# A change to a kernel

A Trainium2 kernel in raw Bass. Each change is traced through the code before it is run; then its result is given, and at the end why.

## The inputs

From the reference program:

~~~python
D_MODEL = 1024
BATCH = 1
SEQ = 512
DEPTH = 1
CHUNK = 64
N_META = 16
PAD = CHUNK - N_META
A_KDIM = 128
A_HEADS = D_MODEL // A_KDIM
A_FDIM = A_HEADS * A_KDIM
A_WIDTH = D_MODEL // 2
A_VDIM = A_WIDTH // A_HEADS
POOL_WINDOWS = (2, 4, 8, 16)
B_GROUPS = 4
B_WIDTH = D_MODEL // 2
B_GDIM = B_WIDTH // B_GROUPS
N_BRANCH = 2
SPLITS = (A_FDIM, 2 * A_FDIM, 2 * A_FDIM + A_WIDTH, 2 * A_FDIM + 2 * A_WIDTH,
          2 * A_FDIM + 2 * A_WIDTH + B_WIDTH, 2 * A_FDIM + 2 * A_WIDTH + B_WIDTH + D_MODEL)
IN_COLS = 2 * A_FDIM + 2 * A_WIDTH + B_WIDTH + N_BRANCH * D_MODEL
D_FF = ((8 * D_MODEL // 3 + 127) // 128) * 128
CONV_W = 3
EPS = 1e-6
DEPTH_2 = 2
HEAD_DIM = 64
N_Q_HEADS = 12
N_KV_HEADS_A = 4
N_MEM_HEADS = 4
N_MEM = 256
MIX_WIDTH = (N_Q_HEADS + N_MEM_HEADS) * HEAD_DIM
W_IN_A = (N_Q_HEADS + 2 * N_KV_HEADS_A + N_MEM_HEADS) * HEAD_DIM
W_IN_B = (3 * N_Q_HEADS + N_MEM_HEADS) * HEAD_DIM
WINDOW = 128
BLOCK = 128
GRID_W = 64
NA_ROWS_MAX = 8
NA_COLS = 16
def setup_inputs(seed=0):
    out = dict(first_inputs(seed))
    for name, value in second_inputs(seed + 1).items():
        if name != "x":
            out[name + "_2"] = value
    return out
def setup_inputs(seed=0):
    import zlib
    import numpy as np
    out = dict(_drawn_inputs(seed))
    spreads = {}
    factors = {'b_f': 8.0,
     'head_norm_g': 2.733,
     'conv_b': 8.0,
     'norm_mix_2': 6.479,
     'norm_ffn_2': 2.726,
     'norm_mem_2': 8.0,
     'norm_final_2': 2.875,
     'sink_a_2': 4.831}
    for name, (base, spread) in spreads.items():
        noise = np.random.default_rng([zlib.crc32(name.encode()), seed]).standard_normal(out[name].shape)
        drawn = base * np.exp(spread * noise) if base else spread * noise
        out[name] = __import__('jax').numpy.asarray(drawn.astype(out[name].dtype))
    for name, factor in factors.items():
        out[name] = (out[name] * factor).astype(out[name].dtype)
    return out
~~~

## The kernel

This version passes the check below. Parts that the changes do not touch are left out, as marked.

~~~python
from contextlib import ExitStack
import concourse.bass as bass
from concourse import mybir
from concourse.alu_op_type import AluOpType as ALU
ACT = mybir.ActivationFunctionType
AX = mybir.AxisListType
F32 = mybir.dt.float32
F32R = mybir.dt.float32r
U8 = mybir.dt.uint8
P = 128
D = 1024
KD = D // P
SEQ = 512
META = 16
T1 = META + SEQ
HALF = T1 // 2
CONV = SEQ + 4
QLO = T1 - CONV
EPS = 1e-6
HEADS = D // P
KEYS = META + SEQ // 2
# ... lines 22 to 24 left out
CHUNKS = SEQ // P
# ... lines 26 to 32 left out
QH = 12
KVA = 4
MH = 4
AH = QH + MH
NMEM = 256
# ... lines 38 to 42 left out
UNIT = KD * P
def columns():
    at, n = {}, 0
# ... lines 46 to 48 left out
        at[name] = n
# ... lines 50 to 53 left out
    at, n = {}, 0
    for name, width in (("ident", P), ("ones", P), ("eps", 1), ("slopes", QH), ("pair_ones", P), ("restart", T1),
                        ("first_counts", 64)):
        at[name] = n
# ... lines 58 to 60 left out
def build(nc, t):
    pc, cc = columns(), constant_columns()
    ctx = ExitStack()
    with ctx:
        def sem(name):
            return ctx.enter_context(nc.semaphore(name))
        fixed = [(nc.sbuf_usable_end - nc.sbuf_bytes_remaining + 31) // 32 * 32]
        def sb(at, name, shape, dt=F32):
            size = 1 if dt == U8 else 4
            for n in shape[1:]:
                size *= n
            x = nc.alloc_sbuf_tensor_at(name, shape, dt, offset=at[0])
            at[0] += (size + 31) // 32 * 32
            return x
        par = sb(fixed, "par", [P, pc["all"]])
# ... lines 76 to 80 left out
        stat = sb(fixed, "stat", [P, 13, 6])
# ... lines 82 to 89 left out
        H = sb(fixed, "H", [P, KD, T1])
        z_hi = sb(fixed, "z_hi", [P, KD, T1], F32R)
        z_lo = sb(fixed, "z_lo", [P, KD, T1], F32R)
        region = fixed[0]
        at = [region]
        qf = sb(at, "qf", [P, 2 * HEADS, T1])
# ... lines 96 to 99 left out
        V = sb(at, "V", [P, CHUNKS, WIDTH])
        V0 = sb(at, "V0", [META, WIDTH])
# ... lines 102 to 112 stand in the diff
        rstd = sb(at, "rstd", [P, T1])
        sig = sb(at, "sig", [P, T1])
        row_scale = rstd
# ... lines 116 to 118 left out
        at = [scratch + 5 * 4 * T1]
        zt = [sb(at, f"zt{i}", [P, T1]) for i in range(2)]
        ta = sb(at, "ta", [P, T1])
        tb = sb(at, "tb", [P, T1])
        at = [region + 2 * HEADS * 4 * T1]
        mix_hi = sb(at, "mix_hi", [P, KD, T1], F32R)
        mix_lo = sb(at, "mix_lo", [P, KD, T1], F32R)
        at = [region]
# ... lines 127 to 137 left out
        at = [k_lo_unused]
# ... lines 139 to 146 left out
        at = [scratch + 5 * 4 * T1]
# ... lines 148 to 157 left out
        at = [region]
# ... lines 159 to 172 left out
        at = [fixed[0] - 2 * 4 * KD * T1]
        ls_third = sb(at, "ls2", [P, 4, 3 * P])
        last_bias = sb(at, "bias2", [P, 3 * NMEM])
        bias = [(first_bias, sb([(spare_bias, early_con)[l]], f"bias1_{l}", [P, 3 * NMEM]), last_bias)
# ... lines 177 to 181 left out
        at = [scratch]
# ... lines 183 to 199 left out
        ps = [ctx.enter_context(nc.psum_tensor(f"ps{i}", [P, 2, 512], F32)) for i in range(4)]
        def out528(i):
            return ps[i][:, :, 0:HALF]
        def out516(i):
            return ps[i][:, :, 0:CONV // 2]
        def late(x):
            return x[:, QLO:T1]
        def two(x):
            return x.rearrange("p (b n) -> p b n", b=2)
        masks = all_masks[:, 0:LEVELS * P].rearrange("p (g l b) -> p g l b", g=2, l=LEVELS)
        meta_mask = all_masks[0:META, LEVELS * P + 2:]
        ident = con[:, cc["ident"]:cc["ident"] + P]
# ... lines 212 to 215 left out
        def vec(name, i=0):
            return par[:, bass.ds(pc[name] + i, 1)]
# ... lines 218 to 235 left out
        def last_keys():
            return chunked(kk[:, KEYS:], 2)[:, :, ::-1]
        def chunked(x, n):
            return x.rearrange("p (c t) -> p c t", c=n)
        x_loaded = [sem(f"x_loaded{c}") for c in range(CHUNKS)]
        ident_loaded, meta_loaded, par_loaded = sem("ident_loaded"), sem("meta_loaded"), sem("par_loaded")
        const_loaded, late_loaded = sem("const_loaded"), sem("late")
        w_loaded = [sem("w_loaded0"), sem("w_loaded1")]
        hi_done = sem("hi_done")
# ... lines 245 to 256 stand in the diff
        mx = stage("mx", "clear", "ln", "scan", "sub", "exp", "mul_r", "mul_l", "k", "kd_sub", "kd_exp", "log_k", "less", "qe_exp",
                   "qe", "turn", "score_read", "kdt", "meta", "states", "vh", "o", "o_read")
        oas = stage("oa", "sq", "inv", "scaled", "z", "hi", "lo", "last_lo", "pin_lo", "sum")
        brs = stage("br", "sig", "a", "mixed", "hi", "lo")
# ... lines 261 to 267 left out
        def rounds(prefix, *counts, start={}):
            sems = stage(prefix, *counts[0])
            base, out = {n: start.get(n, 0) for n in sems}, []
            for c in counts:
                out.append(Round(sems, dict(base)))
# ... lines 273 to 280 stand in the diff
        n2, norm_a0, norm_f0, norm_a1, norm_f1 = rounds("late", late_counts, twice, late_counts,
                                                             {**late_counts, "z": KD}, late_counts)
        norm_a, norm_f = (norm_a0, norm_a1), (norm_f0, norm_f1)
        fin_x = sem("fin_x")
        ffn_counts = {"conv": 6 * FH, "sig": 2 * FH, "si": 2 * FH, "g": 2 * FH, "hi": 2 * FH, "lo": 2 * FH}
        f1, *ffn2 = rounds("ffn", ffn_counts, {**ffn_counts, "conv": 0}, {**ffn_counts, "conv": 0})
        masks_ready = sem("masks_ready")
        mem_loaded, mem_step, mem_turned = sem("mem_loaded"), sem("mem_step"), sem("mem_turned")
        mem_hi, mem_lo = sem("mem_hi"), sem("mem_lo")
        mem_keys, mem_values = sem("mem_keys"), sem("mem_values")
        att_counts = {"mk_hi": 1, "mk_lo": 1, "scaled": 10, "q_hi": 10, "q_lo": 10, "va": 1, "vd": 1, "v23": 1, "s": 4 * AH, "ls": 4 * AH, "neg": AH, "exp": 4 * AH, "t": 4 * AH,
# ... lines 292 to 296 left out
        ones_set = sem("ones_set")
        rpb_loaded = [sem(f"rpb_loaded{i}") for i in range(3)]
        att_loaded, out_sent = sem("att_loaded"), sem("out_sent")
# ... lines 300 to 311 left out
        UNITS, WIDTHS = {}, []
        for name, count, width in STREAM:
            UNITS[name] = len(WIDTHS)
            WIDTHS += [width] * count
        FREED, so_far = {}, (0, 0)
# ... lines 317 to 328 left out
        def shaped(tokens, x):
            return two(x[:, 0:CONV]) if tokens == CONV else x[:, 0:tokens]
        def z_tile(x, k, tokens):
            return late(x[:, k, :]) if tokens == CONV else x[:, k, 0:tokens]
# ... lines 333 to 337 left out
        def turned_blocks(x):
            return ((blocked(x)[:, 1:], slice(0, 7)), (blocked(x)[:, 0:1], slice(7, 8)))
# ... lines 340 to 349 stand in the diff
            return ps[2 + k % 4 // 2][:, k % 2, k // 4 * NMEM:(k // 4 + 1) * NMEM]
        def ls(r, b):
# ... lines 352 to 370 left out
        HALF_SEQ, DONE = SEQ // 2, (KD - 1) * P
# ... lines 372 to 384 left out
        def head_steps(eng, step, first=0):
# ... lines 386 to 409 left out
        def cols(w, c0, kt=KD, k0=0, width=P):
            return w[k0 * P:(k0 + kt) * P, bass.ds(c0, width)].rearrange("(k p) c -> p k c", p=P)
        def turn_of(level):
            return level + 1 if level <= 3 else level + 3
        @block.sync
# ... lines 415 to 430 stand in the diff
                load(n + 2 * h + 2, 0, cols(w_in, h * P + P))
                load(n + 2 * h + 3, 1, cols(w_in, h * P + (D + P)))
            sp.dma_start(mask_rows[:, :], t["level_masks"]).then_inc(late_loaded, 16)
            sp.dma_start(pool_w[:, :, :], t["w_pool"][0].rearrange("g c d -> c g d")).then_inc(late_loaded, 16)
            for i in range(4):
                load(UNITS["v"] + i, i % 2, cols(w_in, 2 * D, 2, 2 * i, 512), 2, 512)
            for first, c0 in ((0, 2 * D + 2 * WIDTH), (4, 2 * D + WIDTH)):
                with sp.Fori(0, 2) as i:
                    n = UNITS["pinog"] + first + 2 * i
                    load(n, 0, cols(w_in, i * (2 * P) + c0))
# ... lines 441 to 451 left out
            def ffn(tag, w_up, w_down):
                for b, half in enumerate("ab"):
                    if tag == "" and b == 1:
                        sp.wait_ge(used, UNITS["up_a"] + 2)
# ... lines 456 to 513 left out
            for c in range(CHUNKS):
                sp.wait_ge(last[("out_dve", "out_pool")[c % 2]], c // 2 + 1)
                sp.wait_ge(last["out_act"], c + 1)
                sp.dma_start(t["out"][0, c * P:(c + 1) * P, :], out_rows[:, c, :]).then_inc(out_sent, 16)
            sp.wait_ge(out_sent, 16 * CHUNKS)
        @block.gpsimd
        def _(pool):
            for s, count in ((lo_done, 2), (used, 2), (ps_free[0], 1), (ps_free[1], 1), (mx["scan"], 1),
                             (mx["turn"], 1), (mx["score_read"], 2), (mx["o"], 1), (mx["o_read"], 1),
                             (brs["mixed"], 2), (brs["lo"], 2), (f1["lo"], 1)):
# ... lines 524 to 536 stand in the diff
            pool.memset(pool_b[:, :], 0.0).then_inc(pools["step"], 1)
            steps = 3
            for g, w in enumerate(WINDOWS):
                pool.wait_ge(ps_free[g % 2], FREED["pinog"][g % 2] + 2 + g // 2)
# ... lines 541 to 592 left out
            for l in range(2):
# ... lines 594 to 596 left out
                def biases(h, g, r):
# ... lines 598 to 603 left out
                    else:
# ... lines 605 to 612 left out
                        x.then_inc(s["bias"], 1)
                biases(0, 0, 0)
                biases(1, 0, 1)
                pool.wait_ge(used, UNITS[f"out{l}"] + 2)
# ... lines 617 to 620 left out
            for half in range(2):
                c = 2 * half + 1
                pool.wait_ge(last["inv"], 6 * half + 6)
                done = (DONE, 4 * P)[half]
# ... lines 625 to 627 left out
        def _(act):
            def split_hi(n, s, width=UNIT):
                act.wait_ge(w_loaded[s], (n - s) * 8 + 16)
                act.wait_ge(used, n + 1)
                act.activation(w_hi[s][:, 0:width], raw[s][:, 0:width], ACT.Copy).then_inc(hi_done, 1)
            act.preload_act_table_set("sqrt_and_others")
            act.wait_ge(n1["clear"], 1)
            act.wait_ge(meta_loaded, 16)
            act.activation(meta_square[:, :], meta_rows[:, :], ACT.Square, accum_out=stat[0:META, 6, 0:1])\
# ... lines 637 to 669 stand in the diff
                act.wait_ge(*s.at("inv", 1))
                act.activation(stat[0:width, 1, 0:n], stat[0:width, 0, 0:n], ACT.Sqrt).then_inc(s["root"], 1)
            def late_root(s, tokens):
                n, width = pieces(tokens)
                act.wait_ge(*s.at("inv", 1))
                act.activation(stat[0:width, 1, 0:n], stat[0:width, 0, 0:n], ACT.Sqrt).then_inc(s["root"], 1)
            def late_scale(s, tokens, into=row_scale):
                act.wait_ge(*s.at("wide", 1))
                act.activation(shaped(tokens, into), psv(tokens, 3), ACT.Copy).then_inc(s["copied"], 1)
            n = UNITS["qf"]
            def qf_step(h):
                split_hi(n + 2 * h + 2, 0)
                act.wait_ge(used, n + 2 * h + 3)
                act.activation(two(late(sig)), out516(0), ACT.Sigmoid).then_inc(qs["sig"], 1)
                split_hi(n + 2 * h + 3, 1)
# ... lines 685 to 692 stand in the diff
                               bias=lbc[:, 0, h:h + 1]).then_inc(mx["ln"], 1)
            def log_keys(h):
                act.wait_ge(mx["sub"], LEVELS * h)
                act.wait_ge(mx["k"], h + 1)
                act.activation(B[:, 0:KEYS], kk[:, 0:KEYS], ACT.Ln, bias=tiny[:, :])
                act.activation(chunked(B[:, KEYS:], 2), last_keys(), ACT.Ln, bias=tiny[:, :]).then_inc(mx["log_k"], 1)
            n = UNITS["v"]
            act.preload_act_table_set("natural_log_exp_and_others")
            act.wait_ge(lb_step, 3)
            act.activation(lbc[:, 2:4, :], lbc[:, 0:2, :], ACT.Exp).then_inc(lb_step, 1)
# ... lines 703 to 708 stand in the diff
            split_hi(n + 4, 0)
            act.wait_ge(used, n + 6)
            act.activation(V0[:, :], ps[1][0:META, 0, :], ACT.Copy).then_inc(ps_free[1], 1)
            act.activation(V[:, 0:2, :], ps[2][:, :, :], ACT.Copy).then_inc(vs["act"], 1)
            split_hi(n + 5, 1)
            n = UNITS["pinog"]
            with act.Fori(0, 2) as i:
                for s in range(2):
                    split_hi(n + 2 * i + s + 2, s)
                    act.wait_ge(used, n + 2 * i + s + 3)
                    act.activation(two(pin[:, 2 * i + s, PADC:]), out528(s), ACT.Copy).then_inc(ps_free[s], 1)
# ... lines 720 to 729 left out
            for j in range(4):
# ... lines 731 to 734 left out
                act.wait_ge(used, n + j + 7)
# ... lines 736 to 784 left out
            def squared(p):
# ... lines 786 to 815 left out
            def residual_squares(name, tokens, sems, g=None, g2=None, order=None):
                n, freed = UNITS[name], FREED[name]
                def one(m, s, width):
                    if sems:
                        act.wait_ge(ps_free[s], freed[s] + 2 + m // 2)
                        hi, x, square = z_tile(z_hi, m, tokens), h_tile(tokens, m), sq[s][:, 0:tokens]
                        if order:
                            z, x = (ur, vr)[s][:, 0:tokens], natural(x)
                            if m >= 2:
                                act.wait_ge(*sems.at("z_lo", m - 1))
                            for to, blocks in turned_blocks(z):
                                done = act.activation(to, x[:, blocks], ACT.Identity, scale=g(m))
                            done.then_inc(sems["z"], 1)
                            act.wait_ge(*sems.at("z", m + 1))
                            act.activation(hi, z, ACT.Copy).then_inc(sems["z_hi"], 1)
                            for to, blocks in turned_blocks(square):
                                done = act.activation(to, x[:, blocks], ACT.Square)
                            done.then_inc(sems["sq"], 1)
                        else:
                            if g:
                                act.activation(hi, x, ACT.Identity, scale=g(m)).then_inc(sems["z_hi"], 1)
                            act.activation(square, x, ACT.Square).then_inc(sems["sq"], 1)
                        if g2:
                            act.activation((ur, vr)[s][:, 0:tokens], x, ACT.Square, scale=g2(m))\
                               .then_inc(sems["sq"], 1)
# ... lines 841 to 894 left out
            def last_squares():
# ... lines 896 to 917 left out
                for half in range(2):
# ... lines 919 to 927 left out
                    for i in range(2):
                        c = 2 * half + i
                        if c == 3:
                            act.activation(out_rows[:, c, 4 * P:DONE], out_rows[:, c, 4 * P:DONE], ACT.Identity,
                                           scale=last_scale(c))
# ... lines 933 to 973 left out
            def layer(l):
                n, freed = UNITS[f"qk{l}"], FREED[f"qk{l}"]
                queries, keys, s = 6, (2, 6)[l], atts[l]
                def rounded_heads(m):
# ... lines 978 to 983 left out
                    if l and (m < queries or m >= queries + keys):
                        for to, of in TURNED:
                            done = act.activation(hi[:, :, to], tile[:, :, of], ACT.Copy)
                    else:
                        done = act.activation(hi, tile, ACT.Copy)
# ... lines 989 to 1023 left out
                def exps(h, r, memory, blocks):
                    for b in blocks:
                        lo, width = span(memory, b, l)
                        act.activation(ls(r, b)[:, lo:lo + width], ls(r, b)[:, lo:lo + width], ACT.Exp,
                                       bias=neg_max[r][:, b:b + 1])\
# ... lines 1029 to 1037 left out
                def step(h, r, n_, g):
# ... lines 1039 to 1044 left out
                    if mid:
                        act.wait_ge(*s.at("neg", h))
                        if l == 0 and not memory:
                            act.activation(sink_exp[(r + 2) % 3][:, :], neg_max[(r + 2) % 3][:, :], ACT.Exp,
                                           bias=vec("sink", h - 1))
# ... lines 1050 to 1080 left out
        def _(dve):
            def split_lo(n, s, width=UNIT):
                dve.wait_ge(hi_done, n + 1)
                dve.tensor_tensor(w_lo[s][:, 0:width], raw[s][:, 0:width], w_hi[s][:, 0:width].bitcast(F32),
                                  ALU.subtract).then_inc(lo_done, 1)
# ... lines 1086 to 1140 stand in the diff
            dve.tensor_tensor(lbc[:, 2, :], lb0, lb1, ALU.max).then_inc(lb_step, 1)
            dve.wait_ge(lb_step, 1)
            dve.tensor_tensor(lbc[:, 0, :], lb0, lbc[:, 2, :], ALU.subtract).then_inc(lb_step, 1)
            dve.tensor_tensor(lbc[:, 1, :], lb1, lbc[:, 2, :], ALU.subtract).then_inc(lb_step, 1)
            def norm_inverse(s, tokens):
                n, width = pieces(tokens)
                v, root, y, yy, f, better = (stat[0:width, i, 0:n] for i in range(6))
                dve.wait_ge(*s.at("sum", 1))
                dve.tensor_scalar(v, ps[2][0:width, 0, 0:n], 1.0 / D, EPS, ALU.mult, ALU.add).then_inc(s["inv"], 1)
                dve.wait_ge(*s.at("root", 1))
                dve.reciprocal(y, root).then_inc(s["inv"], 1)
                dve.wait_ge(*s.at("inv", 2))
                dve.tensor_tensor(yy, y, y, ALU.mult).then_inc(s["inv"], 1)
                dve.wait_ge(*s.at("inv", 3))
                dve.tensor_tensor(f, yy, v, ALU.mult).then_inc(s["inv"], 1)
                dve.wait_ge(*s.at("inv", 4))
                dve.tensor_scalar(f, f, -0.5, 1.5, ALU.mult, ALU.add).then_inc(s["inv"], 1)
                dve.wait_ge(*s.at("inv", 5))
                dve.tensor_tensor(better, y, f, ALU.mult).then_inc(s["inv"], 1)
                dve.wait_ge(*s.at("wide", 1))
# ... lines 1161 to 1165 left out
            def late_inverse(s, tokens, row=0, done=1, roots=1):
                n, width = pieces(tokens)
                v, root, y, yy, f, better = (stat[0:width, row + i, 0:n] for i in range(6))
                dve.wait_ge(*s.at("root", roots))
                dve.reciprocal(y, root).then_inc(s["inv"], 1)
                dve.wait_ge(*s.at("inv", done + 1))
                dve.tensor_tensor(yy, y, y, ALU.mult).then_inc(s["inv"], 1)
                dve.wait_ge(*s.at("inv", done + 2))
                dve.tensor_tensor(f, yy, v, ALU.mult).then_inc(s["inv"], 1)
                dve.wait_ge(*s.at("inv", done + 3))
                dve.tensor_scalar(f, f, -0.5, 1.5, ALU.mult, ALU.add).then_inc(s["inv"], 1)
# ... lines 1177 to 1183 stand in the diff
                split_lo(n + 2 * h + 3, 1)
            def scan(h):
                dve.wait_ge(mx["ln"], h + 1)
                dve.tensor_tensor_scan(A[:, :], restart, lf[:, :], 0.0, ALU.mult, ALU.add).then_inc(mx["scan"], 1)
            def keys(h):
# ... lines 1189 to 1191 left out
                dve.tensor_scalar(kk[:, 0:KEYS], qf[:, 2 * h + 1, 0:KEYS], lbc[:, 2, h:h + 1], lbc[:, 1, h:h + 1],
# ... lines 1193 to 1195 left out
            def less_decay(h):
                dve.wait_ge(mx["scan"], h + 2)
                dve.wait_ge(mx["log_k"], h + 1)
                dve.tensor_tensor(B[:, :], B[:, :], A[:, :], ALU.subtract).then_inc(mx["less"], 1)
# ... lines 1200 to 1274 left out
            def head(h):
# ... lines 1276 to 1307 left out
                for g in range(2):
                    pair = slice(g * 2 * P, (g + 1) * 2 * P)
# ... lines 1310 to 1402 left out
                    dve.wait_ge(*sems.at("sq", done + 1))
# ... lines 1404 to 1413 left out
                            dve.wait_ge(*sems.at("z_hi", m + 1))
                            if order_out:
                                dve.tensor_tensor(lo, (ur, vr)[s][:, 0:tokens], hi, ALU.subtract)\
                                   .then_inc(sems["z_lo"], 1)
                            else:
                                dve.scalar_tensor_tensor(lo, h_tile(tokens, m), g(m), hi, ALU.mult, ALU.subtract)\
                                   .then_inc(sems["z_lo"], 1)
# ... lines 1421 to 1451 left out
                    dve.tensor_tensor(stat[:, 11, 0:4], stat[:, 5, 0:4], stat[:, 5, 0:4], ALU.mult).then_inc(s["inv"], 1)
# ... lines 1453 to 1508 left out
                    dve.tensor_tensor(tile, tile, ps[1][:, half, 0:HALF_SEQ], ALU.add).then_inc(last["add"], 1)
# ... lines 1510 to 1516 left out
                    dve.tensor_scalar(v.rearrange("p (b o) -> p b o", o=1), ps[0][:, :, half:half + 1], 1.0 / D, EPS, ALU.mult, ALU.add).then_inc(last["inv"], 1)
# ... lines 1518 to 1520 left out
                    dve.tensor_tensor(yy, y, y, ALU.mult).then_inc(last["inv"], 1)
                    dve.wait_ge(last["inv"], done + 3)
                    dve.tensor_tensor(f, yy, v, ALU.mult).then_inc(last["inv"], 1)
                    dve.wait_ge(last["inv"], done + 4)
                    dve.tensor_scalar(f, f, -0.5, 1.5, ALU.mult, ALU.add).then_inc(last["inv"], 1)
                    dve.wait_ge(last["inv"], done + 5)
                    dve.tensor_tensor(better, y, f, ALU.mult).then_inc(last["inv"], 1)
# ... lines 1528 to 1601 left out
            def layer(l):
# ... lines 1603 to 1605 left out
                def scaled(m):
                    s_, pair = m % 2, m // 2
# ... lines 1608 to 1612 left out
                def rest_heads(m):
# ... lines 1614 to 1621 left out
                    if l and (m < first_key or m >= first_key + keys):
                        for to, of in TURNED:
                            done = dve.tensor_tensor(lo[:, :, to], tile[:, :, of], hi[:, :, to].bitcast(F32), ALU.subtract)
                    else:
                        done = dve.tensor_tensor(lo, tile, hi.bitcast(F32), ALU.subtract)
# ... lines 1627 to 1701 left out
                def step(h, r, n_, g):
                    banded, front, back, done = n_ < QH, n_ < AH, 2 <= n_ < AH + 2, n_ >= 3
# ... lines 1704 to 1714 left out
                    if done:
                        y = chunked(y_bank(r), 4)
                        sums, total = y[:, :, HD:VS], row_sum[r][:, :].rearrange("p (c o) -> p c o", o=1)
                        factor = rsum[r][:, :].rearrange("p (c o) -> p c o", o=1)
# ... lines 1719 to 1750 left out
                for half in range((1, 2)[l]):
                    count, width = ((2, KVA * HD), (4, 384))[l]
                    final = half == (0, 1)[l]
                    for i in range(count):
                        m = count * half + i
                        first = 8 * i // count
# ... lines 1757 to 1779 left out
        def _(pe):
# ... lines 1781 to 1794 left out
            def outs528(i):
                return [(ps[i][:, b, 0:HALF], b * HALF, HALF) for b in range(2)]
# ... lines 1797 to 1805 stand in the diff
                            outs = outs_of(s)
                        else:
                            outs = outs528(s) if tokens == T1 else [(ps[s][:, 0, 0:tokens], 0, tokens)]
                        if tile_ready:
                            pe.wait_ge(lo_done, n + 2 * i + s + 3)
                            for k in range(kt):
                                if s == 0:
                                    tile_ready(k)
                                x = products(s, k, 0, hi[:, k, :], lo[:, k, :], outs, k == 0, k == kt - 1)
                                if in_unit and s == 1 and k == 3:
                                    in_unit()
                        else:
                            pe.wait_ge(hi_done, n + 2 * i + s + 1)
                            for k in range(kt):
                                rounded(s, k, 0, hi[:, k, :], lo[:, k, :], outs, k == 0)
                            pe.wait_ge(lo_done, n + 2 * i + s + 3)
                            for k in range(kt):
                                x = rest(s, k, 0, hi[:, k, :], outs, k == kt - 1)
                        x.then_inc(used, 1)
                        if after_unit and tile_ready and s == 0:
                            after_unit()
                if tile_ready:
# ... lines 1828 to 1879 stand in the diff
                pe.wait_ge(*s.at("acc", KD + 1))
# ... lines 1881 to 1884 left out
            def norm_spread(s, tokens, row=5, done=6, bank=0):
                n, width = pieces(tokens)
                pe.wait_ge(*s.at("inv", done))
                for c in range(n):
                    b, lo = divmod(c * width, CONV // 2) if tokens == CONV else (bank, c * width)
# ... lines 1890 to 1905 stand in the diff
                pe.wait_ge(lo_done, n + i + 3)
                s = i % 2
                def value_products(into):
                    for kk_ in range(2):
                        k = 2 * i + kk_
                        for zz, ww, a, b in ((z_hi, w_hi, k == 0, False), (z_lo, w_hi, False, False),
                                             (z_hi, w_lo, False, k == KD - 1)):
# ... lines 1913 to 1919 left out
                value_products([(ps[1], 0, 0)]).then_inc(used, 1)
# ... lines 1921 to 2394 left out
    par = np.zeros((P, pc["all"]), np.float32)
# ... lines 2396 to 2436 left out
~~~

## The check

Each version is built for the chip and then run in the instruction-level simulator with its race detector on. The run must end, and the outputs must be finite and agree with the reference within bounds. A version can fail by a data race, a semaphore race, a deadlock, NaN or inf, wrong values, a read of memory that it has not written, or a refusal by the build. The simulator fills memory that was never written with NaN and refuses most reads of bytes that still belong to an earlier tile.

## Change 1, to the kernel above

~~~diff
--- before.py
+++ after.py
@@ -102,11 +102,13 @@
         scratch = at[0]
         at = [first_rows]
         x_rows = sb(at, "x_rows", [P, CHUNKS, D])
-        z_rows = sb(at, "z_rows", [P, CHUNKS, D])
+        zx_hi = sb(at, "zx_hi", [P, KD, T1], F32R)
+        zx_lo = sb(at, "zx_lo", [P, KD, T1], F32R)
         z_meta = sb(at, "z_meta", [P, KD, META])
         meta_rows = sb(at, "meta_rows", [META, D])
         meta_square = sb(at, "meta_square", [META, D])
         assert at[0] <= scratch
+        x_square, x_product = sb([scratch], "x_square", [P, D]), sb([scratch + 4 * D], "x_product", [P, D])
         at = [scratch]
         sq = [sb(at, f"sq{i}", [P, T1]) for i in range(2)]
         acc = sb(at, "acc", [P, T1])
@@ -245,12 +247,12 @@
         lo_done = sem("lo_done")
         used = sem("used")
         ps_free = [sem(f"ps_free{i}") for i in range(2)]
-        x_turned, meta_turned = sem("x_turned"), sem("meta_turned")
-        x_copied, meta_copied = sem("x_copied"), sem("meta_copied")
+        meta_turned, meta_copied = sem("meta_turned"), sem("meta_copied")
+        x_copied = {"act": sem("x_copied_act"), "dve": sem("x_copied_dve")}
         lb_step = sem("lb_step")
         def stage(prefix, *names):
             return {n: sem(f"{prefix}_{n}") for n in names}
-        qs = stage("qf", "sig")
+        qs = stage("qf", "sig", "q", "f_sig")
         og_sig = sem("og_sig")
         vs = stage("v", "act", "dve", "exchange", "backward")
         pools = stage("pool", "step", "ready", "sum", "free")
@@ -273,8 +275,9 @@
                 for n in sems:
                     base[n] += c[n]
             return out
-        n1 = stage("first", "clear", "sq", "inv", "root", "rows_pool", "rows_act", "rows_dve", "meta_wide", "meta_z",
-                   "turned", "hi", "lo")
+        n1 = stage("first", "clear", "sq", "sq_last", "inv", "root", "meta_z", "turned", "hi", "lo", "wide", "factor", "scaled",
+                   "scaled_hi", "scaled_lo")
+        RAW_HEADS = 3
         late_counts = {"z": 0, "z_hi": KD, "z_lo": KD, "sq": KD, "acc": KD + 1, "sum": 1, "root": 1, "inv": 6, "wide": 1,
                        "copied": 1}
         twice = {**late_counts, "sq": 2 * KD, "acc": 2 * KD + 2, "root": 2, "inv": 15, "wide": 2}
@@ -340,10 +343,12 @@
         def banks(i):
             return (ps[1][:, 1, :], ps[2][:, 0, :], ps[2][:, 1, :])[i % 3]
         def z_bank(k):
-            i, b = ((1, 0), (1, 1), (2, 0), (2, 1), (3, 0), (3, 1), (1, 0), (1, 1))[k]
+            i, b = ((2, 0), (2, 1), (3, 0), (3, 1), (1, 0), (1, 1), (2, 0), (2, 1))[k]
             return ps[i][:, b, :]
-        def x_bank(c):
-            return ps[(0, 2, 3, 2)[c]]
+        COPIES = {"act": (0, 1, 4, 7), "dve": (5, 2, 3, 6)}
+        def x_copies(k):
+            who = "act" if k in COPIES["act"] else "dve"
+            return x_copied[who], COPIES[who].index(k) + 1
         def first_scale(column, rows=P):
             return stat[0:rows, 5, column:column + 1]
         def turned_memory(k):
@@ -415,16 +420,17 @@
         def _(sp):
             sp.dma_start(con[:, 0:P], t["constants"][:, 0:P]).then_inc(ident_loaded, 16)
             sp.dma_start(meta_rows[:, :], t["meta_tokens"]).then_inc(meta_loaded, 16)
-            for c in range(CHUNKS):
-                sp.dma_start(x_rows[:, c, :], t["x"][0, c * P:(c + 1) * P, :]).then_inc(x_loaded[c], 16)
-            sp.dma_start(par[:, :], t["parameters"]).then_inc(par_loaded, 16)
             def load(n, s, src, kt=KD, width=P):
                 sp.wait_ge(lo_done, n + 1)
                 sp.dma_start(raw[s][:, 0:kt * width].rearrange("p (k c) -> p k c", k=kt), src)\
                   .then_inc(w_loaded[s], 16)
             w_in = t["w_in"][0]
             n = UNITS["qf"]
-            load(n, 0, cols(w_in, 0))
+            for c in range(CHUNKS):
+                sp.dma_start(x_rows[:, c, :], t["x"][0, c * P:(c + 1) * P, :]).then_inc(x_loaded[c], 16)
+                if c == 0:
+                    load(n, 0, cols(w_in, 0))
+                    sp.dma_start(par[:, :], t["parameters"]).then_inc(par_loaded, 16)
             load(n + 1, 1, cols(w_in, D))
             sp.dma_start(con[:, P:], t["constants"][:, P:]).then_inc(const_loaded, 16)
             with sp.Fori(0, HEADS - 1) as h:
@@ -524,13 +530,15 @@
                 pool.nop().then_inc(s, count)
             for name, count in ATT_START.items():
                 pool.nop().then_inc(atts[0][name], count)
-            for c in range(3):
-                lo = 0 if c < 2 else D // 2
-                if c != 1:
-                    pool.wait_ge(n1["inv"], (6, 0, 12)[c])
-                pool.tensor_scalar(z_rows[:, c, lo:], x_rows[:, c, lo:], first_scale(c + 1), 1.0, ALU.mult, ALU.mult)\
-                    .then_inc(n1["rows_pool"], 1)
+            pool.wait_ge(n1["factor"], 2)
+            pool.wait_ge(meta_copied, 1)
+            for k in range(KD):
+                pool.wait_ge(*x_copies(k))
+                if k >= 2:
+                    pool.wait_ge(n1["scaled_lo"], k - 1)
+                pool.tensor_tensor(zt[k % 2][:, :], H[:, k, :], row_scale[:, :], ALU.mult).then_inc(n1["scaled"], 1)
             pool.wait_ge(const_loaded, 16)
+            pool.wait_ge(used, UNITS["qf"] + 2 * RAW_HEADS + 2)
             pool.memset(pin[:, :, 0:PADC], 0.0).then_inc(pools["step"], 1)
             pool.wait_ge(masks_ready, 1)
             pool.memset(pool_a[:, :], 0.0).then_inc(pools["step"], 1)
@@ -637,33 +645,37 @@
                .then_inc(n1["sq"], 1)
             def row_squares(c):
                 act.wait_ge(x_loaded[c], 16)
-                act.activation(z_rows[:, c, :], x_rows[:, c, :], ACT.Square, accum_out=stat[:, 6, c + 1:c + 2])\
+                act.activation(x_square[:, :], x_rows[:, c, :], ACT.Square, accum_out=stat[:, 6, c + 1:c + 2])\
                    .then_inc(n1["sq"], 1)
-            def row_root(first, count, done):
-                act.wait_ge(n1["inv"], done + 1)
-                act.activation(stat[:, 1, first:first + count], stat[:, 0, first:first + count], ACT.Sqrt)\
-                   .then_inc(n1["root"], 1)
+            def x_copy(k):
+                act.wait_ge(n1["lo"], k + 2)
+                act.activation(H[:, k, META:], z_bank(k), ACT.Copy).then_inc(x_copied["act"], 1)
             row_squares(0)
+            split_hi(0, 0)
             act.wait_ge(meta_turned, 1)
-            act.activation(H[:, :, 0:META], ps[3][:, 0, 0:KD * META].rearrange("p (k t) -> p k t", k=KD), ACT.Copy)\
+            act.activation(H[:, :, 0:META], ps[0][:, 1, 0:KD * META].rearrange("p (k t) -> p k t", k=KD), ACT.Copy)\
                .then_inc(meta_copied, 1)
-            row_squares(1)
-            row_root(0, 3, 0)
-            row_squares(2)
-            row_squares(3)
-            row_root(3, 2, 6)
-            split_hi(0, 0)
-            act.wait_ge(n1["inv"], 12)
-            act.activation(z_rows[:, 2, 0:D // 2], x_rows[:, 2, 0:D // 2], ACT.Identity, scale=first_scale(3))\
-               .then_inc(n1["rows_act"], 1)
-            act.wait_ge(n1["meta_z"], 2)
-            act.activation(z_hi[:, :, 0:META], z_meta[:, :, :], ACT.Copy).then_inc(n1["hi"], 1)
+            for c in range(1, CHUNKS - 1):
+                act.wait_ge(n1["sq"], c + 1)
+                row_squares(c)
+            act.wait_ge(n1["meta_z"], 1)
+            act.activation(zx_hi[:, :, 0:META], z_meta[:, :, :], ACT.Copy).then_inc(n1["hi"], 1)
             act.wait_ge(par_loaded, 16)
             for k in range(KD):
                 act.wait_ge(n1["turned"], k + 1)
-                act.activation(z_hi[:, k, META:], z_bank(k), ACT.Identity, scale=vec("norm1", k))\
+                act.activation(zx_hi[:, k, META:], z_bank(k), ACT.Identity, scale=vec("norm1", k))\
                    .then_inc(n1["hi"], 1)
+                if k == 1:
+                    act.wait_ge(n1["inv"], 1)
+                    act.activation(stat[:, 1, 0:5], stat[:, 0, 0:5], ACT.Sqrt).then_inc(n1["root"], 1)
+                elif k in (2, 3):
+                    x_copy(k - 2)
+            x_copy(4)
             split_hi(1, 1)
+            x_copy(7)
+            act.wait_ge(n1["wide"], 1)
+            act.activation(row_scale[:, 0:KEYS + P], ps[3][:, 0, 0:KEYS + P], ACT.Copy).then_inc(n1["factor"], 1)
+            act.activation(row_scale[:, KEYS + P:], ps[3][:, 1, 0:P], ACT.Copy).then_inc(n1["factor"], 1)
             act.wait_ge(const_loaded, 16)
             def norm_act(s, tokens):
                 n, width = pieces(tokens)
@@ -685,8 +697,28 @@
                 act.wait_ge(used, n + 2 * h + 4)
                 act.activation(two(qf[:, 2 * h + 1, :]), out528(1), ACT.Sigmoid, bias=vec("b_f", h))\
                    .then_inc(ps_free[1], 1)
-            with act.Fori(0, HEADS) as h:
-                qf_step(h)
+            def raw_step(h):
+                def scaled_tile(k):
+                    act.wait_ge(n1["scaled"], k + 1)
+                    act.activation(z_hi[:, k, :], zt[k % 2][:, :], ACT.Identity, scale=vec("norm1", k))\
+                       .then_inc(n1["scaled_hi"], 1)
+                split_hi(n + 2 * h + 2, 0)
+                act.wait_ge(ps_free[0], FREED["qf"][0] + 2 + h)
+                act.activation(late(sig), late(qf[:, 2 * h, :]), ACT.Sigmoid).then_inc(qs["sig"], 1)
+                for k in range(4 * h - 2, 4 * h):
+                    if 0 <= k < KD:
+                        scaled_tile(k)
+                split_hi(n + 2 * h + 3, 1)
+                act.wait_ge(ps_free[1], FREED["qf"][1] + 2 + h)
+                act.activation(qf[:, 2 * h + 1, :], qf[:, 2 * h + 1, :], ACT.Sigmoid, bias=vec("b_f", h))\
+                   .then_inc(qs["f_sig"], 1)
+                for k in range(4 * h, 4 * h + 2):
+                    if 0 <= k < KD:
+                        scaled_tile(k)
+            for h in range(RAW_HEADS):
+                raw_step(h)
+            with act.Fori(0, HEADS - RAW_HEADS) as h:
+                qf_step(h + RAW_HEADS)
             def logarithms(h):
                 act.wait_ge(mx["scan"], h + 1)
                 act.activation(lf[:, :], qf[:, 2 * h + 1, :], ACT.Ln, scale=lbc[:, 1, h:h + 1],
@@ -703,6 +735,7 @@
             split_hi(n + 2, 0)
             act.wait_ge(lb_step, 10)
             act.wait_ge(ps_free[1], FREED["v"][1] + 1)
+            act.wait_ge(qs["f_sig"], RAW_HEADS)
             logarithms(0)
             log_keys(0)
             split_hi(n + 3, 1)
@@ -1086,55 +1119,49 @@
             dve.memset(stat[:, 6, 0:1], 1.0).then_inc(n1["clear"], 1)
             dve.memset(minus[:, :], -1.0)
             dve.memset(tiny[:, :], 1e-37)
-            def copied(c):
-                dve.wait_ge(x_turned, c + 1)
-                dve.tensor_copy(H[:, :, META + c * P:META + (c + 1) * P],
-                                x_bank(c)[:, :, :].rearrange("p b (k t) -> p (b k) t", k=4))\
-                   .then_inc(x_copied, 1)
-            def row_inverse(first, count, done, squared):
-                v, root, y, yy, f, better = (stat[:, i, first:first + count] for i in range(6))
-                dve.wait_ge(n1["sq"], squared)
-                dve.tensor_scalar(v, stat[:, 6, first:first + count], 1.0 / D, EPS, ALU.mult, ALU.add)\
-                   .then_inc(n1["inv"], 1)
-                dve.wait_ge(n1["root"], 1 + done // 6)
+            def x_copy(k):
+                dve.tensor_copy(H[:, k, META:], z_bank(k)).then_inc(x_copied["dve"], 1)
+            def row_inverse():
+                v, root, y, yy, f, better = (stat[:, i, 0:5] for i in range(6))
+                dve.wait_ge(n1["root"], 1)
                 dve.reciprocal(y, root).then_inc(n1["inv"], 1)
-                dve.wait_ge(n1["inv"], done + 2)
+                dve.wait_ge(n1["inv"], 2)
                 dve.tensor_tensor(yy, y, y, ALU.mult).then_inc(n1["inv"], 1)
-                dve.wait_ge(n1["inv"], done + 3)
+                dve.wait_ge(n1["inv"], 3)
                 dve.tensor_tensor(f, yy, v, ALU.mult).then_inc(n1["inv"], 1)
-                dve.wait_ge(n1["inv"], done + 4)
+                dve.wait_ge(n1["inv"], 4)
                 dve.tensor_scalar(f, f, -0.5, 1.5, ALU.mult, ALU.add).then_inc(n1["inv"], 1)
-                dve.wait_ge(n1["inv"], done + 5)
+                dve.wait_ge(n1["inv"], 5)
                 dve.tensor_tensor(better, y, f, ALU.mult).then_inc(n1["inv"], 1)
-            row_inverse(0, 3, 0, 3)
-            copied(0)
-            dve.wait_ge(n1["meta_wide"], 1)
+            split_lo(0, 0)
             dve.wait_ge(meta_copied, 1)
+            dve.wait_ge(par_loaded, 16)
             dve.tensor_tensor(z_meta[:, :, :], H[:, :, 0:META],
-                              ps[0][:, 0, 0:META].rearrange("p (o t) -> p o t", o=1).to_broadcast([P, KD, META]),
-                              ALU.mult).then_inc(n1["meta_z"], 1)
-            dve.wait_ge(par_loaded, 16)
-            dve.wait_ge(n1["meta_z"], 1)
-            dve.tensor_tensor(z_meta[:, :, :], z_meta[:, :, :],
                               par[:, pc["norm1"]:pc["norm1"] + KD].rearrange("p (k o) -> p k o", o=1)
                                  .to_broadcast([P, KD, META]), ALU.mult).then_inc(n1["meta_z"], 1)
-            row_inverse(3, 2, 6, 5)
-            dve.wait_ge(n1["inv"], 12)
-            for lo in (0, D // 2):
-                dve.tensor_scalar(z_rows[:, 3, lo:lo + D // 2], x_rows[:, 3, lo:lo + D // 2], first_scale(4), 1.0,
-                                  ALU.mult, ALU.mult).then_inc(n1["rows_dve"], 1)
-            split_lo(0, 0)
             dve.wait_ge(n1["hi"], 1)
-            dve.tensor_tensor(z_lo[:, :, 0:META], z_meta[:, :, :], z_hi[:, :, 0:META].bitcast(F32), ALU.subtract)\
+            dve.tensor_tensor(zx_lo[:, :, 0:META], z_meta[:, :, :], zx_hi[:, :, 0:META].bitcast(F32), ALU.subtract)\
                .then_inc(n1["lo"], 1)
+            dve.wait_ge(x_loaded[CHUNKS - 1], 16)
+            dve.tensor_tensor_reduce(x_product[:, :], x_rows[:, CHUNKS - 1, :], x_rows[:, CHUNKS - 1, :], 1.0, 0.0,
+                                     ALU.mult, ALU.add, stat[:, 6, CHUNKS:CHUNKS + 1]).then_inc(n1["sq_last"], 1)
             for k in range(KD):
+                if k == 1:
+                    dve.wait_ge(n1["sq"], 4)
+                    dve.wait_ge(n1["sq_last"], 1)
+                    dve.tensor_scalar(stat[:, 0, 0:5], stat[:, 6, 0:5], 1.0 / D, EPS, ALU.mult, ALU.add)\
+                       .then_inc(n1["inv"], 1)
+                elif k == 3:
+                    row_inverse()
                 dve.wait_ge(n1["hi"], k + 2)
-                dve.scalar_tensor_tensor(z_lo[:, k, META:], z_bank(k), vec("norm1", k),
-                                         z_hi[:, k, META:].bitcast(F32), ALU.mult, ALU.subtract)\
+                dve.scalar_tensor_tensor(zx_lo[:, k, META:], z_bank(k), vec("norm1", k),
+                                         zx_hi[:, k, META:].bitcast(F32), ALU.mult, ALU.subtract)\
                    .then_inc(n1["lo"], 1)
+            x_copy(5)
             split_lo(1, 1)
-            for c in range(1, CHUNKS):
-                copied(c)
+            x_copy(2)
+            x_copy(3)
+            x_copy(6)
             dve.wait_ge(const_loaded, 16)
             lb0 = par[:, pc["lb0"]:pc["lb0"] + 8]
             lb1 = par[:, pc["lb1"]:pc["lb1"] + 8]
@@ -1177,7 +1204,29 @@
                 dve.wait_ge(*s.at("inv", done + 4))
                 dve.tensor_tensor(better, y, f, ALU.mult).then_inc(s["inv"], 1)
             n = UNITS["qf"]
-            with dve.Fori(0, HEADS) as h:
+            dve.wait_ge(n1["factor"], 2)
+            for h in range(RAW_HEADS):
+                def scaled_tile(k):
+                    dve.wait_ge(n1["scaled_hi"], k + 1)
+                    dve.scalar_tensor_tensor(z_lo[:, k, :], zt[k % 2][:, :], vec("norm1", k),
+                                             z_hi[:, k, :].bitcast(F32), ALU.mult, ALU.subtract)\
+                       .then_inc(n1["scaled_lo"], 1)
+                query = late(qf[:, 2 * h, :])
+                dve.wait_ge(used, n + 2 * h + 3)
+                dve.tensor_tensor(two(query), out516(0), two(row_scale[:, QLO:]), ALU.mult).then_inc(ps_free[0], 1)
+                split_lo(n + 2 * h + 2, 0)
+                dve.wait_ge(qs["sig"], h + 1)
+                dve.tensor_tensor(query, query, late(sig), ALU.mult).then_inc(qs["q"], 1)
+                for k in range(4 * h - 2, 4 * h):
+                    if 0 <= k < KD:
+                        scaled_tile(k)
+                dve.wait_ge(used, n + 2 * h + 4)
+                dve.tensor_tensor(two(qf[:, 2 * h + 1, :]), out528(1), two(row_scale[:, :]), ALU.mult)                   .then_inc(ps_free[1], 1)
+                split_lo(n + 2 * h + 3, 1)
+                for k in range(4 * h, 4 * h + 2):
+                    if 0 <= k < KD:
+                        scaled_tile(k)
+            with dve.Fori(RAW_HEADS, HEADS) as h:
                 split_lo(n + 2 * h + 2, 0)
                 dve.wait_ge(qs["sig"], h + 1)
                 dve.tensor_tensor(two(late(qf[:, 2 * h, :])), out516(0), two(late(sig)), ALU.mult).then_inc(ps_free[0], 1)
@@ -1797,9 +1846,10 @@
             def outs516(i):
                 return [(ps[i][:, b, 0:CONV // 2], QLO + b * CONV // 2, CONV // 2) for b in range(2)]
             def gemm(name, tokens, count, hi, lo, kt=KD, tile_ready=None, outs_of=None, after_unit=None, in_unit=None,
-                     wide=0):
+                     wide=0, first=0):
                 n, freed = UNITS[name], FREED[name]
                 def pair(i, tile_ready, outs_of=outs_of):
+                    i = i + first
                     for s in range(2):
                         pe.wait_ge(ps_free[s], freed[s] + 1 + i)
                         if outs_of:
@@ -1828,52 +1878,33 @@
                     pair(0, tile_ready, None if wide else outs_of)
                     for i in range(1, wide):
                         pair(i, None, None)
-                    first = max(wide, 1)
-                    with pe.Fori(0, count - first) as i:
-                        pair(i + first, None)
+                    with pe.Fori(0, count - max(wide, 1)) as i:
+                        pair(i + max(wide, 1), None)
                 else:
                     with pe.Fori(0, count) as i:
                         pair(i, None)
             def late_tile(s):
                 return lambda k: pe.wait_ge(*s.at("z_lo", k + 1))
-            def x_turn(c):
-                for k in range(KD):
-                    x = pe.transpose(x_bank(c)[:, k // 4, k % 4 * P:(k % 4 + 1) * P],
-                                     x_rows[:, c, k * P:(k + 1) * P], ident)
-                x.then_inc(x_turned, 1)
             def z_turn(k, c):
-                return pe.transpose(z_bank(k)[:, c * P:(c + 1) * P], z_rows[:, c, k * P:(k + 1) * P], ident)
+                return pe.transpose(z_bank(k)[:, c * P:(c + 1) * P], x_rows[:, c, k * P:(k + 1) * P], ident)
             pe.wait_ge(ident_loaded, 16)
             pe.wait_ge(meta_loaded, 16)
             for k in range(KD):
-                x = pe.transpose(ps[3][:, 0, k * META:(k + 1) * META], meta_rows[:, k * P:(k + 1) * P],
+                x = pe.transpose(ps[0][:, 1, k * META:(k + 1) * META], meta_rows[:, k * P:(k + 1) * P],
                                  ident[0:META, 0:META])
             x.then_inc(meta_turned, 1)
-            pe.wait_ge(x_loaded[0], 16)
-            x_turn(0)
-            pe.wait_ge(n1["inv"], 6)
-            pe.wait_ge(x_copied, 1)
-            pe.matmul(ps[0][:, 0, 0:META], first_scale(0, META).to_broadcast([META, P]), ident[0:META, 0:META],
-                      start=True, stop=True).then_inc(n1["meta_wide"], 1)
-            pe.wait_ge(meta_copied, 1)
-            for c in range(2):
-                pe.wait_ge(n1["rows_pool"], c + 1)
+            for c in range(CHUNKS):
+                pe.wait_ge(x_loaded[c], 16)
                 for k in range(6):
-                    z_turn(k, c)
-            for k in range(6):
-                if k == 0:
-                    pe.wait_ge(n1["rows_act"], 1)
-                elif k == 4:
-                    pe.wait_ge(n1["rows_pool"], 3)
-                if k % 4 == 0:
-                    pe.wait_ge(n1["rows_dve"], 1 + k // 4)
-                z_turn(k, 2)
-                z_turn(k, 3).then_inc(n1["turned"], 1)
+                    x = z_turn(k, c)
+                    if c == CHUNKS - 1:
+                        x.then_inc(n1["turned"], 1)
             def first_tile(k):
                 pe.wait_ge(n1["lo"], k + 2)
-                if k in (1, 2):
+                if k in (3, 4):
+                    pe.wait_ge(*x_copies(k - 3))
                     for c in range(CHUNKS):
-                        x = z_turn(k + 5, c)
+                        x = z_turn(k + 3, c)
                     x.then_inc(n1["turned"], 1)
             def norm_sum(s, tokens):
                 n, width = pieces(tokens)
@@ -1890,16 +1921,30 @@
                     x = pe.matmul(ps[3][:, b, lo:lo + width], stat[0:width, row, c:c + 1].to_broadcast([width, P]),
                                   ident[0:width, 0:width], start=True, stop=True)
                 x.then_inc(s["wide"], 1)
-            def turn_two():
-                x_turn(1)
-                x_turn(2)
-            def turn_last():
-                pe.wait_ge(x_copied, 2)
-                x_turn(3)
-            gemm("qf", T1, HEADS, z_hi, z_lo, KD, first_tile, lambda s: (outs516, outs528)[s](s), turn_two, turn_last)
+            def factors():
+                pe.wait_ge(n1["inv"], 6)
+                pe.wait_ge(*x_copies(2))
+                pe.wait_ge(*x_copies(3))
+                pe.matmul(ps[3][:, 0, 0:META], first_scale(0, META).to_broadcast([META, P]), ident[0:META, 0:META],
+                          start=True, stop=True)
+                for c in range(CHUNKS):
+                    b, lo = divmod(META + c * P, KEYS + P)
+                    x = pe.matmul(ps[3][:, b, lo:lo + P], first_scale(c + 1).to_broadcast([P, P]), ident,
+                                  start=True, stop=True)
+                x.then_inc(n1["wide"], 1)
+            def qf_outs(s):
+                return (outs516, outs528)[s](s)
+            def first_outs(s):
+                if s:
+                    pe.wait_ge(*x_copies(4))
+                    pe.wait_ge(*x_copies(5))
+                return qf_outs(s)
+            pe.wait_ge(meta_copied, 1)
+            gemm("qf", T1, RAW_HEADS, zx_hi, zx_lo, KD, first_tile, first_outs, None, factors)
+            gemm("qf", T1, HEADS - RAW_HEADS, z_hi, z_lo, KD, lambda k: pe.wait_ge(n1["scaled_lo"], k + 1), qf_outs,
+                 first=RAW_HEADS)
             uses = [HEADS, HEADS]
             pe.wait_ge(const_loaded, 16)
-            pe.wait_ge(x_copied, 4)
             n = UNITS["v"]
             into = [(ps[2], 0, META), (ps[2], 1, META + P), (ps[3], 0, META + 2 * P), (ps[3], 1, META + 3 * P)]
             for i in range(4):
~~~

### Trace

1. Hunks in order.
- Memory: `z_rows` is replaced by `zx_hi`, `zx_lo` (F32R, 8x528); `x_square` and `x_product` go at `scratch` and `scratch + 4096`.
- Semaphores: `x_turned` goes; `x_copied` splits into act and dve; `qs` gains `q`, `f_sig`; the stages of `n1` change.
- `z_bank` starts at ps[2]; `COPIES` and `x_copies` are new.
- SP: the first weight load and `par` move behind x chunk 0.
- Pool: eight `scaled` multiplies into `zt`; a wait on `used` before the `pin` memset.
- ACT: squares, copies of raw x from PSUM, `row_scale` copies, `raw_step`.
- DVE: meta product, last square, inverse, raw heads.
- PE: raw x transposes, `factors`, two `gemm("qf")` calls.

2. Algebra. The first three heads use x times norm1, without the rstd factor; the output is multiplied per token by `row_scale`. The later ones use `z_hi`, `z_lo` from H*row_scale*norm1. Meta: `z_meta` = H meta times norm1, also unscaled. Consistent.

3. Space for `zx`. Each is 8*528*4 = 16896 bytes, 33792 together; `z_rows` was 16384, so growth is 17408 bytes. `assert at[0] <= scratch` guards it. `first_rows` is defined in left-out lines, so the total cannot be formed. `qf` is written while `zx` is still read: if `first_rows` lay inside `qf` heads 0 to 2, that would clash; its position is unseen. The wait `used >= UNITS["qf"] + 2*RAW_HEADS + 2` before the `pin` memset suggests that `pin` overlaps `zx`.

4. Scratch. `x_square` covers scratch 0..4096, `x_product` 4096..8192. A tile of T1 is 2112 bytes: sq0 0, sq1 2112, acc 4224, rstd 6336..8448, sig 8448 if `acc` is followed by `rstd`. Does `x_product` overlap `row_scale`? Possibly, at 6336..8192. ACT writes `row_scale` after `n1["wide"]`, which follows `inv >= 6`. That follows DVE's `inv` 1, issued behind `dve.wait_ge(n1["sq_last"], 1)`. Ordered. `zt` starts at scratch + 10560, clear of both.

5. `row_squares` reuse of `x_square`: c=1 waits sq >= 2. The meta square gives 1, row 0 gives 2, row 1 gives 3, row 2 gives 4. Loop `range(1, 3)`: c=1 waits 2, c=2 waits 3. DVE waits `sq` 4. All counts match.

6. Stat columns. The clear memset touches `stat[:, 6, 0:1]`; column 4 comes from `tensor_tensor_reduce` into `stat[:, 6, 4:5]`. Columns 0..4 of row 6 are filled. The `v` tensor_scalar increments `inv` to 1; ACT waits 1 and takes the root; `row_inverse` brings 2 to 6. The reciprocal is 2, yy 3, f 4, f 5, better 6; the waits 2, 3, 4, 5 fit. `f = yy*v` reads v, ordered through `root`. `factors` waits 6.

7. PE start. The meta transposes go to ps[0] bank 1, columns 0..127. x transposes for k 0..5 go to ps[2]b0, b1, ps[3]b0, b1, ps[1]b0, b1. `turned` increments at c=3 for each k, in order, so ACT's k wait of k+1 holds. The PE works chunk by chunk across six banks while nobody reads until c=3. During c=3, ACT reads bank k while PE writes bank k+1: different banks.

8. `gemm` with `tile_ready`. s=0 outputs ps[0] banks 0 and 1 (outs516). Meta copy is waited by `pe.wait_ge(meta_copied, 1)`. `ps_free[0] >= freed + 1 + 0` holds with Pool's starting nop. s=0 needs `lo_done >= n + 3`: the nop gives 2 and `split_lo(0, 0)` 3. DVE's `split_lo(0,0)` waits `hi_done` 1, from ACT's `split_hi(0, 0)`, which waits `w_loaded[0] >= 16` and `used >= 1`; the nop count is 2. SP's load waits `lo_done >= 1`. No cycle.

9. `first_tile(k)`: waits `lo >= k + 2`. At k=3, waits `x_copies(0)` = act 1, then turns tile 6 into ps[2]b0; at k=4, `x_copies(1)` = act 2, tile 7 into ps[2]b1. ACT's `x_copy(0)` follows hi step k=2, waiting lo >= 2; `x_copy(1)` follows k=3, waiting lo >= 3. Can ACT reach them? Step k=1 of ACT waits `inv >= 1`, which DVE issues at its k==1 after sq 4 and sq_last. Those are earlier. DVE at k==3 `row_inverse` waits `root`, issued by ACT at k=1. No cycle. DVE's lo for tile 0 reads bank ps[2]b0; `x_copy(0)` waits lo >= 2, which is tile 0's lo. So ACT and DVE never read one bank together, and the `hi` wait keeps DVE behind ACT.

10. `x_copy(4)` on ACT waits lo >= 6; bank ps[1]b0. Then `split_hi(1,1)`: w_loaded[1] >= (1-1)*8+16 = 16. `x_copy(7)` waits lo >= 9. ACT hi for k=6 and 7 wait turned 7 and 8, from PE in `first_tile` 3 and 4, needing lo 5, 6. DVE lo for k=4 needs hi 6 (ACT k=4, turned 5). Fine.

11. DVE copies: x_copy(5), then after `split_lo(1,1)`, 2, 3, 6. The order in `COPIES["dve"]` is (5, 2, 3, 6), matching. ACT order is 0, 1, 4, 7, matching. Does ACT still read those banks? DVE's final lo waited hi 9, so ACT's hi reads are complete. `x_copy(5)` follows lo 5 on the same engine, both reads. Banks 2, 3, 5, 6: 6 is ps[2]b0, 7 is ps[2]b1; PE's turn of 6 precedes. ACT's 4 and 7 are in other banks than DVE's 5, 2, 3, 6. No collision.

12. s=1: `first_outs(1)` waits x_copies(4) = act 3 and x_copies(5) = dve 1 before writing ps[1]. Were these reached by things not depending on s=1? `x_copy(4)` needs lo 6; `x_copy(5)` follows lo 9. Good. `lo_done >= n + 4` needs `split_lo(1,1)`, after hi_done 2. Fine. But does `pair` call outs_of for i=1, 2 in the first gemm? With `tile_ready`, `pair(0, tile_ready, None if wide else outs_of)` and then `pair(i + 1, None)` inside `pe.Fori`, with default `outs_of`. So the `first_outs` waits sit in the loop too, harmless repeats of thresholds already met on semaphores that never fall. That holds for a plain `wait_ge`.

13. `factors` is passed as `in_unit` (after_unit None): it runs at s=1, k==3 of pair 0, in the middle of the ps[1] accumulation. It writes ps[3] banks 0 and 1, with start=True there only; other banks keep their bits. It waits x_copies(2) = dve 2 and x_copies(3) = dve 3. DVE issues these after `split_lo(1,1)`, no dependence on PE's s=1. ps[3]b0 holds meta at 0..15, and chunks: divmod(16+128c, KEYS+P = 272+128 = 400): c=0 (0,16), 1 (0,144), 2 (0,272), 3 (1,0). ACT copies `ps[3][:, 0, 0:400]` into 0:400 and `ps[3][:, 1, 0:128]` into 400:528. Correct. Each start clears the bank's bits, yet nothing accumulates, so the data stay.

14. Meta matmul: `first_scale(0, META).to_broadcast([META, P])` as stationary, K=16 identity: result[m, n] = scale[n]. Stat column 0 rows 0..15 come from the meta square, the others from the memset 1.0. Correct. Precision of the fp32 matmul is as before.

15. Raw heads, DVE h=0: waits `used >= n+3` (nop 2 plus the first unit). Is that value right? ACT's former `qf_step` uses the same threshold. Then query = ps[0]*row_scale, `factor` 2 waited. `ps_free[0]` moves. PE's s=0 for pair 1 waits `freed + 2`. ACT `raw_step` waits `ps_free[0] >= FREED + 2 + h`, start 1, so 2 after h=0: matches. ACT writes `sig` from `late(qf)`; for h=1 it overwrites `sig` which DVE's q multiply of h=0 read. What orders it? ACT h=1 waits ps_free[0] >= 3, incremented by DVE's h=1 multiply, an engine instruction after the q multiply on DVE's strict FIFO. Is completion of the earlier one covered? The DVE completes instructions in order. The query multiply at h=0 must also be complete before `qs["q"]` reads it on DVE: `qs["sig"]` follows ACT's read after ps_free. Ordered.

16. `qs["q"]` is never waited in the printed lines. The final q is read by later DVE or others; left-out readers have many waits after. `f_sig` is waited with RAW_HEADS = 3 before `logarithms(0)`. ACT in-place sigmoid: input written by DVE, waited by ps_free[1]. Fine.

17. `split_hi(n + 2h + 2, 0)` on ACT writes w_hi[0] under `used >= n+2h+3`, and `split_lo` waits hi_done. Matches. ACT h=0 issues it before waiting ps_free. DVE h=0 does the query first, waiting `used` only. No cycle.

18. Scaled tiles. ACT h=0: `range(-2,0)` none, then 0, 1. h=1: 2, 3, then 4, 5. h=2: 6, 7, then `range(8,10)` none. All eight; DVE alike. Pool k=2 waits scaled_lo 1, k=7 waits 6. `zt[k%2]` reuse: lo k-2 complete implies hi k-2 complete. ACT in h=0 waits `scaled` 1 after ps_free[1] >= 2, DVE's f multiply at h=0. DVE then runs `split_lo(n+3)`, needing ACT `split_hi(n+3)`, issued before. No cycle. Pool k=0 needs x_copies(0), factor 2; k=7 needs act 4. Do Pool's later `pin` waits block? `used >= 8` arrives at the raw end with no Pool help other than `scaled`.

19. Does ACT/DVE order in h=1 hold? DVE before f-multiply h=1 does scaled 2, 3, needing ACT's hi 3, 4, issued between `sig` and `split_hi(n+5)`. PE's unit 3 needs lo_done from `split_lo(n+3,1)` at h=0. Good.

20. Second gemm, first=3: `pair(0)` gives i=3; `tile_ready` waits scaled_lo k+1; `ps_free[s] >= freed+4`, met after three raw heads plus the nop. `lo_done >= n + 6 + s + 3`. For s=0, 9 = 2 + 7 splits: unit 6 split by h=2's `split_lo(n+6)`. Good. `pair(i + 1)` in Fori(0, 4) reaches 7. In the closure `i = i + first`; the removed line `first = max(wide, 1)` would have clashed and is gone. The meta tile of `z_hi` comes through H meta; Pool waits `meta_copied`.

21. Engine rules. `tensor_tensor` with PSUM and SBUF input: one PSUM tensor, legal. Pool touches SBUF only. DVE writes z_lo F32R as before. `tensor_tensor_reduce` gets positional arguments whose order is not documented in the Trainium skill; both inputs share quadrant 0.

22. Were removed waits lost? `x_copied >= 4` before V's writes into ps[2], ps[3]: now needs x_copy(7), x_copy(6) and the `row_scale` copies complete. PE waited scaled_lo 8, which follows all x_copies and `factor`. Closed. V writes to ps[1] likewise follow `ps_free`.

23. SP: `load(n)` waits lo_done 1, Pool nop; `load(n+1)` waits 2, also nop. `lbc` is computed on DVE after par. `sig` and `zt` share no printed bytes. The weight-load of `load(n+2)` waits lo_done 3. H is fully written before the residual. The last question is `qf` against `x_rows` and `zx`: `qf` head 0 is written while pairs 1 and 2 still read `zx`; `first_rows` is after `qf` or in V territory in unseen lines, and x_rows reads end before `factor` 2, since all turns precede it.

24. Weighing. Every printed wait closes, with no cycle and no unfilled byte. The riskiest access is `factors` writing ps[3] mid-accumulation, closed by `pe.wait_ge(*x_copies(3))`; next, placement of `zx_lo`, guarded by the assert and the `pin` wait. The remaining risk is in unseen layout lines. The forecast is a pass.

Verdict before the run: it passes the check (chance of passing: 77 in 100).

### Result

The version passed the check. It also gave the right result on a Trainium2 chip.

## Why change 1 passed

A near version deadlocked:

~~~text
DeadlockException: Deadlock detected!
simulate(): machine quiescent with 22 timeline(s) still parked — deadlock:
  core 0 I-1349: parked on SemWait { wait: SyncWait { sync_type: semaphore, id: 113, ant_name: Some("used"), wait_mode: sem_ge_imm, wait_value: Some(5), wait_reg: None }, receive_overhead_ns: 8 }
  core 0 I-14339: parked on SemWait { wait: SyncWait { sync_type: semaphore, id: 112, ant_name: Some("lo_done"), wait_mode: sem_ge_reg, wait_value: None, wait_reg: Some("SP_tmp_199") }, receive_overhead_ns: 0 }
[cut]
~~~

From that version to this one (the hunks that bear on the fault; 9 others are left out):

~~~diff
--- before.py
+++ after.py
@@ -253,5 +253,5 @@
         def stage(prefix, *names):
             return {n: sem(f"{prefix}_{n}") for n in names}
-        qs = stage("qf", "sig", "q", "f", "f_sig")
+        qs = stage("qf", "sig", "q", "f_sig")
         og_sig = sem("og_sig")
         vs = stage("v", "act", "dve", "exchange", "backward")
@@ -705,5 +704,5 @@
                        .then_inc(n1["scaled_hi"], 1)
                 split_hi(n + 2 * h + 2, 0)
-                act.wait_ge(qs["q"], 2 * h + 1)
+                act.wait_ge(ps_free[0], FREED["qf"][0] + 2 + h)
                 act.activation(late(sig), late(qf[:, 2 * h, :]), ACT.Sigmoid).then_inc(qs["sig"], 1)
                 for k in range(4 * h - 2, 4 * h):
@@ -711,5 +710,5 @@
                         scaled_tile(k)
                 split_hi(n + 2 * h + 3, 1)
-                act.wait_ge(qs["f"], h + 1)
+                act.wait_ge(ps_free[1], FREED["qf"][1] + 2 + h)
                 act.activation(qf[:, 2 * h + 1, :], qf[:, 2 * h + 1, :], ACT.Sigmoid, bias=vec("b_f", h))\
                    .then_inc(qs["f_sig"], 1)
@@ -1210,5 +1214,5 @@
                 query = late(qf[:, 2 * h, :])
                 dve.wait_ge(used, n + 2 * h + 3)
-                dve.tensor_tensor(two(query), out516(0), two(row_scale[:, QLO:]), ALU.mult).then_inc(qs["q"], 1)
+                dve.tensor_tensor(two(query), out516(0), two(row_scale[:, QLO:]), ALU.mult).then_inc(ps_free[0], 1)
                 split_lo(n + 2 * h + 2, 0)
                 dve.wait_ge(qs["sig"], h + 1)
@@ -1218,5 +1222,5 @@
                         scaled_tile(k)
                 dve.wait_ge(used, n + 2 * h + 4)
-                dve.tensor_tensor(two(qf[:, 2 * h + 1, :]), out528(1), two(row_scale[:, :]), ALU.mult).then_inc(qs["f"], 1)
+                dve.tensor_tensor(two(qf[:, 2 * h + 1, :]), out528(1), two(row_scale[:, :]), ALU.mult)                   .then_inc(ps_free[1], 1)
                 split_lo(n + 2 * h + 3, 1)
                 for k in range(4 * h, 4 * h + 2):
~~~

The likeliest break is the hand-back of the PSUM pairs in the raw heads. In `pair`, PE waits `pe.wait_ge(ps_free[s], freed[s] + 1 + i)`. Pool's starting `nop` gives 1, enough for `i` = 0 only (taking `FREED["qf"]`, the first entry, as 0). Each later pair needs one increment per bank pair per head. The passing version supplies it on the DVE multiplies that empty `out516(0)` and `out528(1)`, with `.then_inc(ps_free[0], 1)` and `.then_inc(ps_free[1], 1)`. ACT waits on the same counts.

The near version put those increments on `qs["q"]` and `qs["f"]`. ACT was served, but nothing in the raw heads raised `ps_free`. PE finished two units, taking `used` from 2 to 4, then stopped at pair 1, which needs `ps_free[0]` at 2. DVE at `h` = 1 waits `used` for `n + 2 * h + 3` = 5, the value on which I-1349 is parked. ACT at `h` = 1 waits for the same value in `split_hi(n + 2 * h + 2, 0)`, and the message names no engine, so I-1349 may be either wait; both starve for the same unit of PE. The `lo_done` wait through an SP register is a weight load starved behind it.

The rule comes from the code: each wait threshold needs its increments. The message confirms the stall. This version also gave the right result on the chip.

The trace in hindsight. The forecast was right. Steps 15 and 20 decided it: "`ps_free[0]` moves", pair 1 "waits `freed + 2`", and for the second `gemm` "`ps_free[s] >= freed+4`, met after three raw heads plus the nop". Those are the counts that the near version lacked. Steps 3 and 23 rested on left-out layout: `first_rows` is unseen, and "after `qf` or in V territory" was a guess. The pass settles in the simulator that the placement and the argument order of `tensor_tensor_reduce` are accepted, and the chip run gave the right result with both.

To carry over. When a change moves the draining of a matmul's PSUM output to another engine or renames its semaphore, check that each drain still increments the semaphore on which the next matmul pair waits, and count it for the second pair, where the starting credit no longer helps.
